# A change to a kernel

A Trainium2 kernel in raw Bass for eight cores. Each change is traced through the code before it is run; then its result is given, and at the end why.

## The inputs

From the reference program:

~~~python
D_MODEL = 2048
BATCH = 2
SEQ = 8192
DEPTH = 1
D_CONV = D_MODEL // 2
CONV_K = 31
D_SGU = D_MODEL // 2
SGU_GROUPS = 8
SGU_HEAD = D_SGU // SGU_GROUPS
CHUNK = 128
D_FF = 5632
FFN_K = 3
N_MOD = 6
D_IN = 2 * D_CONV + 2 * D_SGU + 2 * D_MODEL
EPS = 1e-6
def setup_inputs(seed: int = 0) -> dict:
    key = jax.random.key(seed)
    ks = jax.random.split(key, 24)
    L, D = DEPTH, D_MODEL
    n = lambda k, shape, s: jax.random.normal(k, shape, jnp.float32) * s
    return {
        "x": n(ks[0], (BATCH, SEQ, D), 1.0),
        "c": n(ks[1], (BATCH, D), 1.0),
        "w_ada": n(ks[2], (L, D, N_MOD * D), 0.5 * D ** -0.5),
        "b_ada": n(ks[3], (L, N_MOD * D), 0.01),
        "norm1_g": 1.0 + n(ks[4], (L, D), 0.02),
        "w_in": n(ks[5], (L, D, D_IN), D ** -0.5),
        "b_in": n(ks[6], (L, D_IN), 0.01),
        "conv_dw_w": n(ks[7], (L, CONV_K, D_CONV), CONV_K ** -0.5),
        "conv_dw_b": n(ks[8], (L, D_CONV), 0.01),
        "conv_ln_g": 1.0 + n(ks[9], (L, D_CONV), 0.02),
        "conv_ln_b": n(ks[10], (L, D_CONV), 0.01),
        "w_conv_out": n(ks[11], (L, D_CONV, D), D_CONV ** -0.5),
        "sgu_ln_g": 1.0 + n(ks[12], (L, D_SGU), 0.02),
        "sgu_ln_b": n(ks[13], (L, D_SGU), 0.01),
        "w_spatial": n(ks[14], (L, SGU_GROUPS, CHUNK, CHUNK), CHUNK ** -0.5),
        "b_spatial": 1.0 + n(ks[15], (L, SGU_GROUPS, CHUNK), 0.01),
        "w_sgu_out": n(ks[16], (L, D_SGU, D), D_SGU ** -0.5),
        "w_out": n(ks[17], (L, D, D), D ** -0.5),
        "norm2_g": 1.0 + n(ks[18], (L, D), 0.02),
        "w_up": n(ks[19], (L, D, 2 * D_FF), D ** -0.5),
        "ffn_dw_w": n(ks[20], (L, FFN_K, 2 * D_FF), FFN_K ** -0.5),
        "ffn_dw_b": n(ks[21], (L, 2 * D_FF), 0.01),
        "w_down": n(ks[22], (L, D_FF, D), D_FF ** -0.5),
        "final_g": 1.0 + n(ks[23], (D,), 0.02),
    }
~~~

## The kernel

This version passes the check below. Parts that the changes do not touch are left out, as marked.

~~~python
import numpy as np
from contextlib import ExitStack
import concourse.bass as bass
import concourse.mybir as mybir
from concourse.bass_utils import run_bass_kernel_spmd
F32 = mybir.dt.float32
BF16 = mybir.dt.bfloat16
AF = mybir.ActivationFunctionType
ALU = mybir.AluOpType
D = 2048
KC = 16
DC = 1024
CC = 8
CONV_K = 31
HALO = CONV_K - 1
EPS = 1e-6
NCORES = 8
SLOT_E = 4096
# ... lines 19 to 25 stand in the diff
    o = 0
# ... lines 27 to 30 left out
class Stretch:
    def __init__(self, h0, width, skip, glu0, own, ulens):
        self.h0, self.W = h0, width
        self.m0, self.M = skip, width - skip
        self.glu0, self.A = glu0, width - glu0
# ... lines 36 to 54 stand in the diff
        self.TM = 768
        self.nslot = 6
        self.ntmp = 5
        self.ndt = 3
# ... lines 59 to 66 left out
        self.at = {}
    def put(self, key, freed):
        b = self.i
        self.at[key] = (b, self.freed[b])
        self.freed[b] = freed
        self.i = (b + 1) % self.n
class Tally:
    def __init__(self, nc, st, known):
        self.nc, self.st, self.known = nc, st, known
# ... lines 76 to 80 left out
    def did(self, name, *key, by=1):
        self.n[name] = self.n.get(name, 0) + by
        self.seen[(name,) + key] = self.n[name]
        return self.sem(name), by
    def ev(self, name, *key):
        if self.known and (name,) + key not in self.known:
            raise KeyError((name,) + key)
        return self.sem(name), self.known.get((name,) + key, 1)
# ... lines 89 to 93 left out
    lo = hh * cfg.HK
# ... lines 95 to 105 left out
def plan_buffers(cfg):
    bank, tmp, dt, xb = Ring(8), Ring(cfg.ntmp), Ring(cfg.ndt), Ring(cfg.nxs)
# ... lines 108 to 115 left out
    def stats(t, which):
        for s in range(2):
            bank.put(("ms", t, which, s), ("std", t, which, s))
# ... lines 119 to 125 left out
    for t in range(n_st):
# ... lines 127 to 134 left out
        for vh in range(2):
            for n in range(cfg.st[t].chunks):
# ... lines 137 to 144 stand in the diff
                bank.put(("umm", t, g, s), ("ug", t, g, s))
                tmp.put(("gu", t, g, s), ("ub", t, g, s))
            for s in range(2):
# ... lines 148 to 156 stand in the diff
                bank.put(("gb", t, j, s), ("sb", t, j, s))
                bank.put(("ga", t, j, s), ("sa", t, j, s))
# ... lines 159 to 196 left out
def _build(cfg, known):
    FC, HK, TM, NTOK, NOUT = cfg.FC, cfg.HK, cfg.TM, cfg.NTOK, cfg.NOUT
    ST = cfg.st
    NST = len(ST)
    nc = bass.Bass("TRN2", target_bir_lowering=False, dynamic_dma_scratch_size=8192)
    voff, NV = vec_layout(cfg)
    BANK, TMP, DT, XS = plan_buffers(cfg)
    def din(name, shape):
        return nc.dram_tensor(name, list(shape), F32, kind="ExternalInput").ap()
    xd = din("xT", [128, KC, NTOK])
    vecs_d = din("vecs", [128, NV])
    bvbc_d = din("bvbc", [128, 1024])
# ... lines 209 to 215 stand in the diff
    w_so_d = din("w_so", [8, 128, SLOT_E // 2])
    w_out_d = din("w_out", [8, 128, SLOT_E])
# ... lines 218 to 221 left out
    with ExitStack() as st:
        def sb(name, shape, dt):
            return st.enter_context(nc.sbuf_tensor(name, list(shape), dt))
        T_ = Tally(nc, st, known)
# ... lines 226 to 242 stand in the diff
        wsp = G[:, 0:1024]
        bsp = G[:, 1024:2048]
# ... lines 245 to 267 stand in the diff
        banks = [st.enter_context(nc.psum_tensor(f"bank{i}", [128, 512], F32)) for i in range(8)]
        def V(name, j):
            o, _ = voff[name]
            return vecs[:, o + j:o + j + 1]
# ... lines 272 to 275 left out
        def bk(*key):
            return banks[BANK[key][0]]
        def tm(*key):
            return tmps[TMP[key][0]]
# ... lines 280 to 282 left out
            return ev(f"xs{XS[key][0]}", *key)
# ... lines 284 to 290 stand in the diff
        def _(pool):
            order = []
            held = [None] * cfg.nslot
            def load(pieces, until):
# ... lines 295 to 297 left out
                for at, src, n in pieces:
                    pool.dma_start(out=slots[s][:, at:at + n], in_=src).then_inc(
# ... lines 300 to 302 left out
            def ada(t, blocks):
                if t == 0:
# ... lines 305 to 311 stand in the diff
                    if j % 2 == 0:
                        load([(0, w_in_d[4 + j // 2], full)], ("gat", t, j + 1, 1))
# ... lines 314 to 341 left out
        def _(sp):
# ... lines 343 to 347 left out
            sp.dma_start(out=vecs[:], in_=vecs_d).then_inc(*did("c_vecs", by=16))
            for q in range(4):
                sp.dma_start(out=x[:, 4 * q:4 * q + 4, :], in_=xd[:, 4 * q:4 * q + 4, 0:TM]).then_inc(
                    *did(f"xin{q}", by=16))
            sp.dma_start(out=maskT, in_=mask_d).then_inc(*did("c_mask", by=16))
            sp.dma_start(out=wsp, in_=wsp_d).then_inc(*did("c_wsp", by=16))
            sp.dma_start(out=bsp, in_=bsp_d).then_inc(*did("c_bsp", by=16))
# ... lines 355 to 360 stand in the diff
                    sp.wait_ge(*ev("bfull_out"))
                    sp.dma_start(out=bvbc, in_=bvbc_d).then_inc(*did("bvbc", t, by=16))
                    sp.dma_start(out=bfull, in_=bfull_d).then_inc(*did("bfin", t, by=16))
                    p = ST[t - 1]
                    for q in range(4):
                        sp.wait_ge(*ev("fin", t - 1, 4 * q + 3))
# ... lines 367 to 372 stand in the diff
                if t + 1 < NST:
                    n_ = ST[t + 1]
# ... lines 375 to 385 left out
        def _(pe):
# ... lines 387 to 393 left out
            def bank(*key):
                b, freed = BANK[key]
                if freed:
                    pe.wait_ge(*ev(*freed))
                return banks[b]
            def mm(psap, pairs):
                n = len(pairs)
                for i, (l, r) in enumerate(pairs):
                    ins = pe.matmul(psap, lhsT=l, rhs=r, start=(i == 0), stop=(i == n - 1))
                return ins
# ... lines 404 to 412 left out
            def stats(t, which, src, cols, squared, halves=(0, 1)):
                for s in halves:
                    c0, n = cols[s]
                    b_ = bank("ms", t, which, s)
                    pe.wait_ge(*ev(*squared))
                    mm(b_[:, :n], [(onesD[:], src[:, k, c0:c0 + n]) for k in range(KC)]).then_inc(
                        *did("ms", t, which, s))
            pe.wait_ge(*ev("ones1"))
            for half in range(2):
                b_ = bank("wsum", half)
                pe.wait_ge(*ev("wsb", half * 4 + 3))
                for gg in range(4):
                    g = half * 4 + gg
                    ins = mm(b_[:, gg * 128:(gg + 1) * 128], [(ones1[:], wsb[:, g, :])])
# ... lines 427 to 433 stand in the diff
                for j in range(CC):
# ... lines 435 to 450 left out
                for vh in range(2):
                    wv = [wv256(slot()), wv256(slot())]
                    for n in range(s_.chunks):
                        b_ = bank("vmm", t, vh, n)
                        for bb in range(2):
                            ins = mm(b_[:, bb * 256:(bb + 1) * 256],
# ... lines 457 to 474 stand in the diff
                        wu = wv256(slot())
                    c = slice((g % 2) * 128, (g % 2 + 1) * 128)
                    for s, (c0, n) in enumerate(s_.uls):
                        lo = s_.m0 + c0
                        mm(bank("umm", t, g, s)[:, :n], [(wu[:, k, c], h[:, k, lo:lo + n]) for k in range(KC)]
                           ).then_inc(*did("umm", t, g, s))
                    for s, (c0, n) in enumerate(s_.uls):
                        b_ = bank("smm", t, g, s)
                        if g == 0 and s == 0:
                            pe.wait_ge(*ev("vn", t, s_.chunks - 1))
# ... lines 485 to 509 stand in the diff
                        wgb, wga = wv256(slot()), wv256(slot())
                        wcs = slot()[:, :].rearrange("p (h k c) -> p h k c", h=2, c=256)
                    c = slice((j % 2) * 128, (j % 2 + 1) * 128)
                    for s, (c0, n) in enumerate(s_.mix):
# ... lines 514 to 521 left out
                        mm(b_[:, :n], [(wcs[:, 1, k, c], ub[:, k, c0:c0 + n]) for k in range(CC)]).then_inc(
# ... lines 523 to 530 stand in the diff
                wo = {}
                for i, (j, s) in enumerate(order):
# ... lines 533 to 539 stand in the diff
                    for k in range(KC):
# ... lines 541 to 544 left out
                    ins.then_inc(*did("omm", t, j, s))
                for hh in range(2):
                    if hh == 1 and t + 1 < NST:
                        stats(t + 1, 0, S, ST[t + 1].nrm, ("sq", t + 1, 0, KC - 1, 1))
                    wu = {}
# ... lines 550 to 556 stand in the diff
                        for half, name in ((1, "upg"), (0, "upv")):
                            b_ = bank(name, t, jf, s)
# ... lines 559 to 584 left out
        def _(act):
# ... lines 586 to 590 left out
            def std(t, which, s, c0, n):
                act.wait_ge(*ev("ms", t, which, s))
                act.activation(out=rstd[:, c0:c0 + n], in_=bk("ms", t, which, s)[:, :n], func=AF.Sqrt,
                               bias=epsT[:], scale=1.0).then_inc(*did("std", t, which, s))
            def apply(t, which, k, s, shift, lo, n):
                act.wait_ge(*ev("nt", t, which, k, s))
                act.activation(out=h[:, k, lo:lo + n], in_=dts[DT["nt", t, which, k, s][0]][:, :n],
                               func=AF.Identity, bias=MOD(shift + k), scale=1.0).then_inc(
                    *did("h", t, which, k, s))
# ... lines 600 to 613 left out
            for t, s_ in enumerate(ST):
# ... lines 615 to 627 left out
                nT = s_.chunks
# ... lines 629 to 644 stand in the diff
                        act.wait_ge(*ev("umm", t, g, s))
# ... lines 646 to 665 stand in the diff
                        act.wait_ge(*ev("gb", t, j, s))
                        act.activation(out=sb_[:, :n], in_=bk("gb", t, j, s)[:, :n], func=AF.Sigmoid,
                                       bias=V("b_gb", j), scale=1.0).then_inc(*did("sb", t, j, s))
                        sa = tmp("sa", t, j, s)
                        act.wait_ge(*ev("ga", t, j, s))
                        act.activation(out=sa[:, :n], in_=bk("ga", t, j, s)[:, :n], func=AF.Sigmoid,
                                       bias=V("b_ga", j), scale=1.0).then_inc(*did("sa", t, j, s))
# ... lines 673 to 679 stand in the diff
                    act.wait_ge(*ev("x1", t, j, s))
# ... lines 681 to 687 stand in the diff
                        for half, name, o in ((1, "upg", "og"), (0, "upv", "ov")):
                            o_ = tmp(o, t, jf, s)
                            jj = half * FC + jf
                            act.wait_ge(*ev(name, t, jf, s))
                            act.activation(out=o_[:, :n], in_=bk(name, t, jf, s)[:, 2:n + 2], func=AF.Identity,
                                           bias=V("fdb", jj), scale=fd(jj, 2)).then_inc(*did(o + "0", t, jf, s))
# ... lines 694 to 722 left out
        def _(dve):
# ... lines 724 to 732 left out
            def scaled(t, which, k, s, src, g0, c0, n):
                d = dtmp("nt", t, which, k, s)
                dve.scalar_tensor_tensor(out=d[:, :n], in0=src, scalar=MOD(g0 + k),
                                         in1=rstd[:, c0:c0 + n], op0=ALU.mult, op1=ALU.mult).then_inc(
                    *did("nt", t, which, k, s))
            def ada(t, blocks):
                if t == 0:
                    for b in blocks:
                        dve.wait_ge(*ev("ada", b))
                        dve.tensor_tensor(out=dv[:, 2 * b:2 * b + 2], in0=bk("ada", b)[:, 0:2],
# ... lines 743 to 754 stand in the diff
                                         in1=rstd[:, 0:p.own], op0=ALU.mult, op1=ALU.mult).then_inc(
                    *did("fin", t, k))
# ... lines 757 to 763 stand in the diff
                dve.tensor_tensor(out=wsb[:, g, :], in0=wsp[:, g * 128:(g + 1) * 128], in1=maskT,
                                  op=ALU.mult).then_inc(*did("wsb", g))
# ... lines 766 to 790 left out
            for t, s_ in enumerate(ST):
                nT = s_.chunks
# ... lines 793 to 808 stand in the diff
                                    final(t - 1, n_fin)
# ... lines 810 to 812 left out
                            recip(t - 1, 2, s, c0, n)
# ... lines 814 to 820 stand in the diff
                    dve.wait_ge(*ev("yout", t - 1))
                for vh in range(2):
                    for n in range(nT):
                        dve.wait_ge(*ev("vmm", t, vh, n))
                        c = slice(vh * 512, (vh + 1) * 512)
                        dve.tensor_tensor(out=vall[:, n, c], in0=bk("vmm", t, vh, n)[:, :], in1=bvbc[:, c],
# ... lines 827 to 833 stand in the diff
                            dve.bn_stats(out=bnst[:, n - 1, 0:6], in_=vall[:, n - 1, 0:512])
# ... lines 835 to 837 left out
                dve.wait_ge(*ev("vg", t, nT - 1))
                dve.bn_stats(out=bnst[:, nT - 1, 0:6], in_=vall[:, nT - 1, 0:512])
                dve.bn_stats(out=bnst[:, nT - 1, 6:12], in_=vall[:, nT - 1, 512:1024]).then_inc(
                    *did("bns", t, nT - 1))
                dve.wait_ge(*ev("bns", t, nT - 1))
# ... lines 843 to 845 left out
                dve.reciprocal(out=bnmv[:, 0:nT, 2], in_=bnmv[:, 0:nT, 2]).then_inc(*did("vrstd", t))
                dve.wait_ge(*ev("vrstd", t))
                for n in range(nT):
# ... lines 849 to 863 stand in the diff
                        d = dtmp("t2", t, g, s)
                        b_ = bk("smm", t, g, s)
                        dve.wait_ge(*ev("smm", t, g, s))
# ... lines 867 to 875 stand in the diff
                            in0=b_[:, at:n].rearrange("p (q c) -> p q c", c=128), scalar=V("slg", g),
                            in1=bf.unsqueeze(1).broadcast_to([128, q, 128]), op0=ALU.mult, op1=ALU.add).then_inc(
                            *did("t2", t, g, s))
                        dve.wait_ge(*ev("t2", t, g, s))
                        dve.wait_ge(*ev("ug", t, g, s))
# ... lines 881 to 909 stand in the diff
                        sa, sb_ = tm("sa", t, j, s), tm("sb", t, j, s)
                        dve.wait_ge(*ev("sb", t, j, s))
                        dve.wait_ge(*ev("yb", t, j, s))
                        dve.tensor_tensor(out=sb_[:, :n], in0=sb_[:, :n], in1=bk("yb", t, j, s)[:, :n],
# ... lines 914 to 921 stand in the diff
                    ada(t, ADA_MRG.get(j, ()))
                if t == 0:
                    dve.wait_ge(*ev("mod", 39))
                    o, _ = voff["n2g"]
                    dve.scalar_tensor_tensor(out=dv[:, 112:128], in0=dv[:, 64:80], scalar=1.0,
                                             in1=vecs[:, o:o + KC], op0=ALU.add, op1=ALU.mult).then_inc(*did("g2p"))
                    dve.wait_ge(*ev("g2p"))
                order = out_order(cfg)
                for i, (j, s) in enumerate(order):
# ... lines 931 to 933 left out
# ... lines 934 to 940 stand in the diff
# ... lines 941 to 946 left out
                    dve.tensor_scalar(out=h[:, :, 0:2], in0=h[:, :, 0:2], scalar1=V("flag", 0), scalar2=None,
                                      op0=ALU.mult).then_inc(*did("hlead", t))
# ... lines 949 to 1001 left out
def _fm(v, n):
    return np.asarray(v, np.float32).reshape(n, 128).T
def prep_shared(cfg, inp):
    FC, HK, DFF = cfg.FC, cfg.HK, cfg.DFF
    f = lambda a: np.asarray(a, np.float32)
    sh = {}
# ... lines 1008 to 1019 left out
    sh["bvbc"] = np.ascontiguousarray(np.broadcast_to(b_in[3072:4096][None, :], (128, 1024)))
# ... lines 1021 to 1027 stand in the diff
        o, n = voff[name]
        assert arr.shape == (128, n), (name, arr.shape, n)
        vecs[:, o:o + n] = arr
# ... lines 1031 to 1034 left out
    put("b_agate", _fm(b_in[1024:2048], CC))
# ... lines 1036 to 1045 stand in the diff
    put("fdb", _fm(f(inp["ffn_dw_b"])[0], 2 * FC))
# ... lines 1047 to 1049 left out
def make_in_maps(cfg, inp):
    x = np.asarray(inp["x"], np.float32)
    c = np.asarray(inp["c"], np.float32)
    B, S, _ = x.shape
# ... lines 1054 to 1056 left out
    sh, voff = prep_shared(cfg, inp)
    in_maps = []
    for core in range(NCORES):
# ... lines 1060 to 1066 left out
        vecs = sh["vecs"].copy()
# ... lines 1068 to 1076 left out
def kernel(**inp):
    cfg = CFG
    x = np.asarray(inp["x"], np.float32)
    B, S, _ = x.shape
# ... lines 1081 to 1088 left out
    for core in range(NCORES):
# ... lines 1090 to 1093 left out
~~~

## The check

Each version is built for the chip and then run in the instruction-level simulator with its race detector on. The run must end, and the outputs must be finite and agree with the reference within bounds. A version can fail by a data race, a semaphore race, a deadlock, NaN or inf, wrong values, a read of memory that it has not written, or a refusal by the build. The simulator fills memory that was never written with NaN and refuses most reads of bytes that still belong to an earlier tile.

## Change 1, to the kernel above

~~~diff
--- before.py
+++ after.py
@@ -19,7 +19,7 @@
 def vec_layout(cfg):
     FC = cfg.FC
     items = [("n1g", KC), ("n2g", KC), ("fg", KC), ("b_aval", CC), ("b_agate", CC), ("b_u", CC),
-             ("b_ga", KC), ("b_gb", KC), ("cdw", CC * CONV_K), ("cdb", CC), ("clg", CC), ("clb", CC),
+             ("b_ga", KC), ("b_gb", KC), ("cdw4", CC * (CONV_K + 3) * 4), ("cdb4", 4 * CC), ("clg4", 4 * CC), ("clb4", 4 * CC),
              ("slg", CC), ("slb", CC), ("fdw", 2 * FC * 3), ("fdb", 2 * FC), ("bada", 96),
              ("flag", 1), ("cT", KC)]
     off = {}
@@ -36,19 +36,23 @@
         self.own, self.lead = own, self.M - own
         self.chunks = width // 128
         self.half = own // 2
-        self.glus = ((0, self.A // 2), (self.A // 2, self.A // 2))
+        g = -(-self.A // 8) * 4
+        self.glus = ((0, g), (g, self.A - g))
         self.mix = ((0, self.half + self.lead), (self.half + self.lead, self.half))
+        pre = self.lead - 2 if self.lead else 0
+        self.n2 = ((pre, self.mix[0][1] - pre), self.mix[1])
+        self.Q = self.M // 4
         self.nrm = ((0, width // 2), (width // 2, width // 2))
         self.uls = ((0, ulens[0]), (ulens[0], ulens[1]))
         self.fin = ((0, self.half), (self.half, self.half))
         self.h2 = 2 - self.lead
-        self.a0 = 30 - (skip - glu0)
+        self.q0 = 8 - (skip - glu0) // 4
 class Cfg:
     def __init__(self):
         self.DFF = 5632
         self.FC = self.DFF // 128
         self.HK = self.FC // 2
-        self.st = (Stretch(0, 768, 126, 96, 640, (386, 256)), Stretch(768, 768, 0, 0, 768, (384, 384)),
+        self.st = (Stretch(0, 768, 124, 92, 640, (388, 256)), Stretch(768, 768, 0, 0, 768, (384, 384)),
                    Stretch(1536, 640, 0, 0, 640, (384, 256)))
         self.NTOK = 2176
         self.NOUT = 2048
@@ -137,8 +141,8 @@
                 bank.put(("vmm", t, vh, n), ("vadd", t, vh, n))
             ada(t, ADA_V[vh])
         for j in range(CC):
-            for s in range(2):
-                bank.put(("cmm", t, j, s), ("ac", t, j, s))
+            for r in range(4):
+                bank.put(("cmm", t, j, r), ("ac", t, j, r))
             ada(t, ADA_CONV[j])
         for g in range(CC):
             for s in range(2):
@@ -148,9 +152,8 @@
                 bank.put(("smm", t, g, s), ("t2", t, g, s))
                 dt.put(("t2", t, g, s), ("ub", t, g, s))
             if g == 0:
-                for s in range(2):
-                    bank.put(("lnm", t, s), ("mean", t, s))
-                    bank.put(("lnq", t, s), ("var", t, s))
+                bank.put(("lnm", t), ("mean", t))
+                bank.put(("lnq", t), ("var", t))
             ada(t, ADA_U.get(g, ()))
         for j in range(KC):
             for s in range(2):
@@ -209,7 +212,8 @@
     bsp_d = din("bsp", [128, 1024])
     wsp_d = din("wspT", [128, 1024])
     mask_d = din("maskT", [128, 128])
-    ident_d = din("ident", [128, 128])
+    eye4_d = din("eye4", [128, 32])
+    onesp_d = din("ones_p", [128, 128])
     w_ada_d = din("w_ada", [48, 128, SLOT_E])
     w_in_d = din("w_in", [32, 128, SLOT_E])
     w_co_d = din("w_co", [8, 128, SLOT_E // 2])
@@ -226,17 +230,20 @@
         did, ev = T_.did, T_.ev
         X = sb("X", [128, KC * TM], F32)
         x = X[:, :].rearrange("p (k t) -> p k t", t=TM)
-        acb = X[:, 0:CC * TM].rearrange("p (c t) -> p c t", t=TM)
+        TQ = TM // 4
+        NG = 4 * CC
+        acb = X[:, 0:CC * TM].rearrange("p (g q) -> p g q", q=TQ)
         vall = X[:, 0:6 * 1024].rearrange("p (n c) -> p n c", c=1024)
         XB = X[:, CC * TM:].bitcast(BF16)
-        a2 = XB[:, 0:CC * TM].rearrange("p (c t) -> p c t", t=TM)
+        a2 = XB[:, 0:CC * TM].rearrange("p (c f q) -> p c f q", f=4, q=TQ)
         ub = XB[:, CC * TM:2 * CC * TM].rearrange("p (c t) -> p c t", t=TM)
-        dgs = [XB[:, i * CONV_K * 128:(i + 1) * CONV_K * 128].rearrange("p (k c) -> p k c", c=128) for i in range(3)]
+        NM = CONV_K + 3
+        DGE = NM * 128
         G = sb("G", [128, HK * TM // 2], F32)
         gbuf = G[:, :].bitcast(BF16).rearrange("p (c t) -> p c t", t=TM)
-        AW = HALO + TM
-        AWW = CC * AW // 2
-        abuf = G[:, 0:AWW].bitcast(BF16).rearrange("p (c t) -> p c t", t=AW)
+        AQ = 8 + TQ
+        AWW = CC * AQ * 2
+        abuf = G[:, 0:AWW].bitcast(BF16).rearrange("p (c f q) -> p c f q", f=4, q=AQ)
         vn = G[:, AWW:AWW + 3072].bitcast(BF16).rearrange("p (n c) -> p n c", c=1024)
         bvbc = G[:, AWW + 3072:AWW + 4096]
         bfull = G[:, AWW + 4096:AWW + 5120]
@@ -245,23 +252,31 @@
         maskT = G[:, 2048:2176]
         sq2 = G[:, HK * TM // 2 - KC * TM // 2:].bitcast(BF16).rearrange("p (k t) -> p k t", t=TM)
         h = sb("h", [128, KC, TM + 2], BF16)
-        S = sb("S", [128, KC, TM], BF16)
+        S_ = sb("S", [128, KC * TM], BF16)
+        S = S_[:, :].rearrange("p (k t) -> p k t", t=TM)
+        ac16 = S_[:, 0:CC * TM].rearrange("p (g q) -> p g q", q=TQ)
+        acsq = S_[:, CC * TM:].rearrange("p (g q) -> p g q", q=TQ)
+        a2p = ac16
+        DG_AT = (0, 1, 2, 0, 1, 0, 1, 0)
+        DG_BEFORE = (None, None, None, 0, 1, 3, 4, 5)
+        dgs = [d.rearrange("p (m f c) -> p m f c", f=4, c=32)
+               for d in (XB[:, 0:DGE], XB[:, DGE:2 * DGE], S_[:, KC * TM - DGE:])]
         slots = [sb(f"slot{i}", [128, SLOT_E], BF16) for i in range(cfg.nslot)]
-        tmps = [sb(f"tmp{i}", [128, 386], F32) for i in range(cfg.ntmp)]
-        dts = [sb(f"dt{i}", [128, 386], F32) for i in range(cfg.ndt)]
+        tmps = [sb(f"tmp{i}", [128, 388], F32) for i in range(cfg.ntmp)]
+        dts = [sb(f"dt{i}", [128, 388], F32) for i in range(cfg.ndt)]
         xs = [sb(f"xs{i}", [128, 386], F32) for i in range(cfg.nxs)]
         rstd = sb("rstd", [128, TM], F32)
-        mean = sb("mean", [128, TM], F32)
+        mean = sb("mean", [128, TQ], F32)
         vecs = sb("vecs_s", [128, NV], F32)
         dv = sb("dv", [128, 96 + 2 * KC], F32)
         wsb = sb("wsb", [128, CC, 128], BF16)
         onesD = sb("onesD", [128, 128], BF16)
-        onesC = sb("onesC", [128, 128], BF16)
+        onesP = sb("onesP", [128, 4, 32], BF16)
         ones1 = sb("ones1", [128, 128], BF16)
-        identb = sb("identb", [128, 128], BF16)
+        eye4 = sb("eye4_s", [128, 32], BF16)
         csb = sb("csb", [128, KC], BF16)
         hcar = sb("hcar", [128, KC, 2], BF16)
-        acar = sb("acar", [128, CC, HALO], BF16)
+        acar = sb("acar", [128, CC, 4, 8], BF16)
         bnst = sb("bnst", [128, 6, 12], F32)
         bnmv = sb("bnmv", [128, 6, 4], F32)
         epsT = sb("epsT", [128, 1], F32)
@@ -284,7 +299,7 @@
         def wv256(sl):
             return sl[:, :].rearrange("p (k c) -> p k c", c=256)
         o_bada = voff["bada"][0]
-        o_cdw = voff["cdw"][0]
+        o_cdw = voff["cdw4"][0]
         up0, up1 = up_order(cfg, 0), up_order(cfg, 1)
         block = st.enter_context(nc.Block())
         @block.gpsimd
@@ -305,7 +320,8 @@
                     for b in blocks:
                         load([(0, w_ada_d[b], SLOT_E)], ("ada", b))
             full, half = SLOT_E, SLOT_E // 2
-            pool.dma_start(out=identb[:], in_=ident_d).then_inc(*did("c_ident", by=16))
+            pool.dma_start(out=eye4[:], in_=eye4_d).then_inc(*did("c_eye", by=16))
+            pool.dma_start(out=onesP[:, :, :].rearrange("p f c -> p (f c)"), in_=onesp_d).then_inc(*did("onesP", by=16))
             ada(0, ADA_N1)
             for t in range(NST):
                 for j in range(CC):
@@ -355,6 +371,14 @@
             sp.dma_start(out=bvbc, in_=bvbc_d).then_inc(*did("bvbc", 0, by=16))
             sp.wait_ge(*ev("bfull", 1))
             sp.dma_start(out=bfull_d, in_=bfull).then_inc(*did("bfull_out", by=16))
+            def channels(t):
+                Q = ST[t].Q
+                for j in range(CC):
+                    for r in range(4):
+                        sp.wait_ge(*ev("a2p", t, 4 * j + r))
+                        for f in range(4):
+                            sp.dma_start(out=a2[32 * r:32 * r + 32, j, f, 0:Q],
+                                         in_=a2p[32 * f:32 * f + 32, 4 * j + r, 0:Q]).then_inc(*did("a2", t, by=16))
             for t, s_ in enumerate(ST):
                 if t > 0:
                     sp.wait_ge(*ev("dmm", t - 1, 1, KC - 1, 1))
@@ -367,6 +391,7 @@
                         sp.dma_start(out=yd[:, 4 * q:4 * q + 4, p.h0 + p.W - p.own - 128:p.h0 + p.W - 128],
                                      in_=x[:, 4 * q:4 * q + 4, p.lead:p.lead + p.own]).then_inc(
                             *did("yout", t - 1, by=16))
+                channels(t)
                 for j, s in out_order(cfg):
                     c0, n = s_.mix[s]
                     xload(("res", t, j, s), j, s_.h0 + s_.m0 + c0, n)
@@ -427,7 +452,6 @@
                 ins.then_inc(*did("wsum", half))
             pe.wait_ge(*ev("csb"))
             ada(0, ADA_N1[:8])
-            pe.wait_ge(*ev("onesC"))
             stats(0, 0, S, ST[0].nrm, ("sq", 0, 0, KC - 1))
             ada(0, ADA_N1[8:])
             for t, s_ in enumerate(ST):
@@ -457,18 +481,24 @@
                                      [(h[:, k, n * 128:(n + 1) * 128], wv[bb][:, k, :]) for k in range(KC)])
                         ins.then_inc(*did("vmm", t, vh, n))
                     ada(t, ADA_V[vh])
+                Q = s_.Q
                 for j in range(CC):
-                    for s, (c0, n) in enumerate(s_.mix):
-                        b_ = bank("cmm", t, j, s)
-                        if s == 0:
-                            pe.wait_ge(*ev("dg", t, j))
-                            if j == 0 and s_.lead:
-                                pe.wait_ge(*ev("aready", t))
-                            elif j == 0:
-                                pe.wait_ge(*ev("ahalo", t))
-                                pe.wait_ge(*ev("glu", t, CC - 1, 1))
-                        mm(b_[:, :n], [(dgs[j % 3][:, k, :], abuf[:, j, c0 + k:c0 + k + n]) for k in range(CONV_K)]
-                           ).then_inc(*did("cmm", t, j, s))
+                    cb = [bank("cmm", t, j, r) for r in range(4)]
+                    pe.wait_ge(*ev("dg", t, j))
+                    if j == 0 and s_.lead:
+                        pe.wait_ge(*ev("aready", t))
+                    elif j == 0:
+                        pe.wait_ge(*ev("ahalo", t))
+                        pe.wait_ge(*ev("glu", t, CC - 1, 1))
+                    for m in range(NM):
+                        for r in range(4):
+                            rows = slice(32 * r, 32 * r + 32)
+                            q = (m + 2) // 4
+                            ins = pe.matmul(cb[r][:, :Q],
+                                            lhsT=dgs[DG_AT[j]][rows, m, :, :].rearrange("p f c -> p (f c)"),
+                                            rhs=abuf[rows, j, (m + 2) % 4, q:q + Q], start=(m == 0),
+                                            stop=(m == NM - 1))
+                    ins.then_inc(*did("cmm", t, j))
                     ada(t, ADA_CONV[j])
                 for g in range(CC):
                     if g % 2 == 0:
@@ -485,25 +515,22 @@
                         at = 0
                         first = 0 if s_.lead else -1
                         if s == 0 and s_.lead:
-                            mm(b_[:, 0:2], [(vn[:, 0, g * 128:(g + 1) * 128], wsb[:, g, 126:128])])
-                            at = 2
+                            mm(b_[:, 0:4], [(vn[:, 0, g * 128:(g + 1) * 128], wsb[:, g, 124:128])])
+                            at = 4
                         for i in range((n - at) // 128):
                             ch = first + 1 + (3 * s) + i
                             ins = mm(b_[:, at:at + 128], [(vn[:, ch, g * 128:(g + 1) * 128], wsb[:, g, :])])
                             at += 128
                         ins.then_inc(*did("smm", t, g, s))
                     if g == 0:
-                        for s, (c0, n) in enumerate(s_.mix):
-                            b_ = bank("lnm", t, s)
-                            if s == 0:
-                                pe.wait_ge(*ev("acc", t, CC - 1))
-                            mm(b_[:, :n], [(onesC[:], S[:, j, c0:c0 + n]) for j in range(CC)]).then_inc(
-                                *did("lnm", t, s))
-                            b_ = bank("lnq", t, s)
-                            if s == 0:
-                                pe.wait_ge(*ev("acq", t, CC - 1))
-                            mm(b_[:, :n], [(onesC[:], S[:, CC + j, c0:c0 + n]) for j in range(CC)]).then_inc(
-                                *did("lnq", t, s))
+                        lnw = onesP[:, :, :].rearrange("p f c -> p (f c)")
+                        b_ = bank("lnm", t)
+                        pe.wait_ge(*ev("onesP"))
+                        pe.wait_ge(*ev("acc", t, CC - 1))
+                        mm(b_[:, :Q], [(lnw, ac16[:, i, 0:Q]) for i in range(NG)]).then_inc(*did("lnm", t))
+                        b_ = bank("lnq", t)
+                        pe.wait_ge(*ev("acq", t, CC - 1))
+                        mm(b_[:, :Q], [(lnw, acsq[:, i, 0:Q]) for i in range(NG)]).then_inc(*did("lnq", t))
                     ada(t, ADA_U.get(g, ()))
                 for j in range(KC):
                     if j % 2 == 0:
@@ -523,8 +550,8 @@
                             *did("yb", t, j, s))
                         b_ = bank("ya", t, j, s)
                         if j == 0 and s == 0:
-                            pe.wait_ge(*ev("a2", t, CC - 1))
-                        mm(b_[:, :n], [(wcs[:, 0, k, c], a2[:, k, c0:c0 + n]) for k in range(CC)]).then_inc(
+                            pe.wait_ge(*ev("a2", t))
+                        mm(b_[:, :n], [(wcs[:, 0, k, c], a2[:, k, :, c0 // 4:(c0 + n) // 4]) for k in range(CC)]).then_inc(
                             *did("ya", t, j, s))
                     ada(t, ADA_MRG.get(j, ()))
                 order = out_order(cfg)
@@ -533,7 +560,7 @@
                     if j // 2 not in wo:
                         wo[j // 2] = wv256(slot())
                     if i == len(order) - 5:
-                        stats(t, 1, sq2, s_.mix, ("sq", t, 1, KC - 1, 0), (0,))
+                        stats(t, 1, sq2, s_.n2, ("sq", t, 1, KC - 1, 0), (0,))
                     c = slice((j % 2) * 128, (j % 2 + 1) * 128)
                     c0, n = s_.mix[s]
                     b_ = bank("omm", t, j, s)
@@ -550,7 +577,7 @@
                     seen = set()
                     for i, (jf, s) in enumerate(up_order(cfg, hh)):
                         if hh == 0 and i == 1:
-                            stats(t, 1, sq2, s_.mix, ("sq", t, 1, KC - 1, 1), (1,))
+                            stats(t, 1, sq2, s_.n2, ("sq", t, 1, KC - 1, 1), (1,))
                         if jf not in wu:
                             wu[jf] = wv256(slot())
                         lo, n = s * s_.half, s_.half + 2
@@ -629,16 +656,18 @@
                 act.wait_ge(*ev("bna", t, nT - 1))
                 act.activation(out=bnmv[:, 0:nT, 2], in_=bnmv[:, 0:nT, 1], func=AF.Sqrt, bias=epsT[:],
                                scale=1.0).then_inc(*did("vstd", t))
+                Q = s_.Q
                 for j in range(CC):
-                    for s, (c0, n) in enumerate(s_.mix):
-                        act.wait_ge(*ev("cmm", t, j, s))
-                        if j == 0 and s == 0:
-                            act.wait_ge(*ev("vn", t, nT - 1))
-                        act.activation(out=acb[:, j, c0:c0 + n], in_=bk("cmm", t, j, s)[:, :n], func=AF.Identity,
-                                       bias=V("cdb", j), scale=1.0).then_inc(*did("ac", t, j, s))
-                    act.wait_ge(*ev("ac", t, j, 1))
-                    act.activation(out=S[:, CC + j, 0:s_.M], in_=acb[:, j, 0:s_.M], func=AF.Square).then_inc(
-                        *did("acq", t, j))
+                    act.wait_ge(*ev("cmm", t, j))
+                    if j == 0:
+                        act.wait_ge(*ev("vn", t, nT - 1))
+                    for r in range(4):
+                        act.activation(out=acb[:, 4 * j + r, 0:Q], in_=bk("cmm", t, j, r)[:, :Q],
+                                       func=AF.Identity, bias=V("cdb4", 4 * j + r), scale=1.0).then_inc(
+                            *did("ac", t, j, r))
+                    act.wait_ge(*ev("ac", t, j, 3))
+                    act.activation(out=acsq[:, 4 * j:4 * j + 4, 0:Q], in_=acb[:, 4 * j:4 * j + 4, 0:Q],
+                                   func=AF.Square).then_inc(*did("acq", t, j))
                 for g in range(CC):
                     for s, (c0, n) in enumerate(s_.uls):
                         gu = tmp("gu", t, g, s)
@@ -646,20 +675,17 @@
                         act.activation(out=gu[:, :n], in_=bk("umm", t, g, s)[:, :n], func=AF.Gelu,
                                        bias=V("b_u", g), scale=1.0).then_inc(*did("ug", t, g, s))
                     if g == 1:
-                        if t > 0:
-                            act.wait_ge(*ev("fin", t - 1, KC - 1))
-                        for s, (c0, n) in enumerate(s_.mix):
-                            act.wait_ge(*ev("lnm", t, s))
-                            act.activation(out=mean[:, c0:c0 + n], in_=bk("lnm", t, s)[:, :n],
-                                           func=AF.Identity).then_inc(*did("mean", t, s))
-                        for s, (c0, n) in enumerate(s_.mix):
-                            act.wait_ge(*ev("var", t, s))
-                            act.activation(out=rstd[:, c0:c0 + n], in_=rstd[:, c0:c0 + n], func=AF.Sqrt,
-                                           bias=epsT[:], scale=1.0).then_inc(*did("lstd", t, s))
+                        act.wait_ge(*ev("lnm", t))
+                        act.activation(out=mean[:, 0:Q], in_=bk("lnm", t)[:, :Q], func=AF.Identity).then_inc(
+                            *did("mean", t))
+                        act.wait_ge(*ev("var", t))
+                        act.activation(out=rstd[:, 0:Q], in_=rstd[:, 0:Q], func=AF.Sqrt, bias=epsT[:],
+                                       scale=1.0).then_inc(*did("lstd", t))
                 for j in range(CC):
                     act.wait_ge(*ev("lt", t, j))
-                    act.activation(out=a2[:, j, 0:s_.M], in_=acb[:, j, 0:s_.M], func=AF.Silu, bias=V("clb", j),
-                                   scale=V("clg", j)).then_inc(*did("a2", t, j))
+                    for i in range(4 * j, 4 * j + 4):
+                        act.activation(out=a2p[:, i, 0:Q], in_=acb[:, i, 0:Q], func=AF.Silu, bias=V("clb4", i),
+                                       scale=V("clg4", i)).then_inc(*did("a2p", t, i))
                 for j in range(KC):
                     for s, (c0, n) in enumerate(s_.mix):
                         sb_ = tmp("sb", t, j, s)
@@ -673,7 +699,7 @@
                 order = out_order(cfg)
                 for i, (j, s) in enumerate(order):
                     if i == len(order) - 5:
-                        std(t, 1, 0, *s_.mix[0])
+                        std(t, 1, 0, *s_.n2[0])
                         if t == 0:
                             act.wait_ge(*ev("mod", 31))
                     c0, n = s_.mix[s]
@@ -681,7 +707,7 @@
                     act.activation(out=sq2[:, j, c0:c0 + n], in_=x[:, j, c0:c0 + n], func=AF.Square).then_inc(
                         *did("sq", t, 1, j, s))
                     for k in NRM2_A.get(i - len(order), ()):
-                        apply(t, 1, k, 0, 48, s_.h2, s_.mix[0][1])
+                        apply(t, 1, k, 0, 48, s_.h2 + s_.n2[0][0], s_.n2[0][1])
                 for hh in range(2):
                     for i, (jf, s) in enumerate(up_order(cfg, hh)):
                         n = s_.half
@@ -743,12 +769,13 @@
                                           in1=vecs[:, o_bada + 2 * b:o_bada + 2 * b + 2], op=ALU.add).then_inc(
                             *did("mod", b))
             def conv_build(t, j):
-                wj = vecs[:, o_cdw + j * CONV_K:o_cdw + (j + 1) * CONV_K]
-                if j >= 3:
-                    dve.wait_ge(*ev("cmm", t, j - 3, 1))
+                wj = vecs[:, o_cdw + j * NM * 4:o_cdw + (j + 1) * NM * 4]
+                if DG_BEFORE[j] is not None:
+                    dve.wait_ge(*ev("cmm", t, DG_BEFORE[j]))
                 dve.tensor_tensor(
-                    out=dgs[j % 3][:, :, :], in0=identb[:, :].unsqueeze(1).broadcast_to([128, CONV_K, 128]),
-                    in1=wj.unsqueeze(2).broadcast_to([128, CONV_K, 128]), op=ALU.mult).then_inc(*did("dg", t, j))
+                    out=dgs[DG_AT[j]].rearrange("p m f c -> p (m f) c"),
+                    in0=eye4[:, :].unsqueeze(1).broadcast_to([128, NM * 4, 32]),
+                    in1=wj.unsqueeze(2).broadcast_to([128, NM * 4, 32]), op=ALU.mult).then_inc(*did("dg", t, j))
             def final(t, k):
                 p = ST[t]
                 dve.scalar_tensor_tensor(out=x[:, k, p.lead:p.M], in0=x[:, k, p.lead:p.M], scalar=V("fg", k),
@@ -757,7 +784,6 @@
             dve.memset(epsT[:], EPS).then_inc(*did("epsT"))
             dve.memset(onesD[:], 1.0 / D).then_inc(*did("onesD"))
             dve.memset(ones1[:], 1.0).then_inc(*did("ones1"))
-            dve.memset(onesC[:], 1.0 / DC).then_inc(*did("onesC"))
             dve.wait_ge(*ev("c_mask"))
             dve.wait_ge(*ev("c_wsp"))
             for g in range(CC):
@@ -793,16 +819,19 @@
                 if t > 0:
                     dve.wait_ge(*ev("dmm", t - 1, 1, KC - 1, 1))
                     dve.wait_ge(*ev("acar", t - 1))
-                    dve.tensor_copy(out=abuf[:, :, 0:HALO], in_=acar[:]).then_inc(*did("ahalo", t))
+                    dve.tensor_copy(out=abuf[:, :, :, 0:8].rearrange("p c f q -> p (c f) q"),
+                                    in_=acar[:, :, :, :].rearrange("p c f q -> p (c f) q")).then_inc(*did("ahalo", t))
                 n_fin = 0
                 for j in range(CC):
                     for s, (c0, n) in enumerate(s_.glus):
                         dve.wait_ge(*ev("sig", t, j, s))
                         dve.wait_ge(*ev("val", t, j, s))
-                        lo = s_.a0 + c0
-                        dve.scalar_tensor_tensor(out=abuf[:, j, lo:lo + n], in0=bk("val", t, j, s)[:, :n],
-                                                 scalar=V("b_aval", j), in1=tm("sg", t, j, s)[:, :n], op0=ALU.add,
-                                                 op1=ALU.mult).then_inc(*did("glu", t, j, s))
+                        lo = s_.q0 + c0 // 4
+                        dve.scalar_tensor_tensor(
+                            out=abuf[:, j, :, lo:lo + n // 4],
+                            in0=bk("val", t, j, s)[:, :n].rearrange("p (q f) -> p f q", f=4), scalar=V("b_aval", j),
+                            in1=tm("sg", t, j, s)[:, :n].rearrange("p (q f) -> p f q", f=4), op0=ALU.add,
+                            op1=ALU.mult).then_inc(*did("glu", t, j, s))
                         if t > 0 and j > 0:
                             for _ in range(2):
                                 if n_fin < KC:
@@ -814,7 +843,8 @@
                     ada(t, ADA_GLU.get(j, ()))
                 if s_.lead:
                     dve.wait_ge(*ev("glu", t, CC - 1, 1))
-                    dve.tensor_scalar(out=abuf[:, :, 0:32], in0=abuf[:, :, 0:32], scalar1=V("flag", 0), scalar2=None,
+                    pre = abuf[:, :, :, 0:9].rearrange("p c f q -> p (c f) q")
+                    dve.tensor_scalar(out=pre, in0=pre, scalar1=V("flag", 0), scalar2=None,
                                       op0=ALU.mult).then_inc(*did("aready", t))
                 dve.wait_ge(*ev("bvbc", t))
                 if t > 0:
@@ -827,7 +857,7 @@
                                           op=ALU.add).then_inc(*did("vadd", t, vh, n))
                         if vh == 0 and n < 3:
                             if n == 0 and t == 0:
-                                dve.wait_ge(*ev("c_ident"))
+                                dve.wait_ge(*ev("c_eye"))
                             conv_build(t, n)
                         if vh == 1 and n > 0:
                             dve.wait_ge(*ev("vg", t, n - 1))
@@ -849,15 +879,18 @@
                     dve.tensor_scalar(out=vn[:, n, :], in0=vall[:, n, :], scalar1=bnmv[:, n, 0:1],
                                       scalar2=bnmv[:, n, 2:3], op0=ALU.subtract, op1=ALU.mult
                                       ).then_inc(*did("vn", t, n))
+                Q = s_.Q
                 for j in range(CC):
                     if j + 3 < CC:
                         conv_build(t, j + 3)
-                    dve.wait_ge(*ev("ac", t, j, 1))
-                    dve.tensor_copy(out=S[:, j, 0:s_.M], in_=acb[:, j, 0:s_.M]).then_inc(*did("acc", t, j))
+                    dve.wait_ge(*ev("ac", t, j, 3))
+                    dve.tensor_copy(out=ac16[:, 4 * j:4 * j + 4, 0:Q], in_=acb[:, 4 * j:4 * j + 4, 0:Q]).then_inc(
+                        *did("acc", t, j))
                     ada(t, ADA_CONV[j])
                 if t + 1 < NST:
-                    e = s_.a0 + s_.A
-                    dve.tensor_copy(out=acar[:], in_=abuf[:, :, e - HALO:e]).then_inc(*did("acar", t))
+                    dve.tensor_copy(out=acar[:, :, :, :].rearrange("p c f q -> p (c f) q"),
+                                    in_=abuf[:, :, :, Q:Q + 8].rearrange("p c f q -> p (c f) q")).then_inc(
+                        *did("acar", t))
                 dve.wait_ge(*ev("bfin", t) if t > 0 else ev("bfull_out"))
                 for g in range(CC):
                     for s, (c0, n) in enumerate(s_.uls):
@@ -867,9 +900,9 @@
                         at = 0
                         bf = bfull[:, g * 128:(g + 1) * 128]
                         if s == 0 and s_.lead:
-                            dve.scalar_tensor_tensor(out=d[:, 0:2], in0=b_[:, 0:2], scalar=V("slg", g),
-                                                     in1=bf[:, 126:128], op0=ALU.mult, op1=ALU.add)
-                            at = 2
+                            dve.scalar_tensor_tensor(out=d[:, 0:4], in0=b_[:, 0:4], scalar=V("slg", g),
+                                                     in1=bf[:, 124:128], op0=ALU.mult, op1=ALU.add)
+                            at = 4
                         q = (n - at) // 128
                         dve.scalar_tensor_tensor(
                             out=d[:, at:n].rearrange("p (q c) -> p q c", c=128),
@@ -881,29 +914,27 @@
                         dve.tensor_tensor(out=ub[:, g, c0:c0 + n], in0=d[:, :n], in1=tm("gu", t, g, s)[:, :n],
                                           op=ALU.mult).then_inc(*did("ub", t, g, s))
                     if g == 1:
-                        for s, (c0, n) in enumerate(s_.mix):
-                            r = rstd[:, c0:c0 + n]
-                            dve.wait_ge(*ev("mean", t, s))
-                            dve.tensor_tensor(out=r, in0=mean[:, c0:c0 + n], in1=mean[:, c0:c0 + n],
-                                              op=ALU.mult).then_inc(*did("msq", t, s))
-                            dve.wait_ge(*ev("msq", t, s))
-                            dve.wait_ge(*ev("lnq", t, s))
-                            dve.tensor_tensor(out=r, in0=bk("lnq", t, s)[:, :n], in1=r, op=ALU.subtract).then_inc(
-                                *did("var", t, s))
+                        r = rstd[:, 0:Q]
+                        dve.wait_ge(*ev("mean", t))
+                        dve.tensor_tensor(out=r, in0=mean[:, 0:Q], in1=mean[:, 0:Q], op=ALU.mult).then_inc(
+                            *did("msq", t))
+                        dve.wait_ge(*ev("msq", t))
+                        dve.wait_ge(*ev("lnq", t))
+                        dve.tensor_tensor(out=r, in0=bk("lnq", t)[:, :Q], in1=r, op=ALU.subtract).then_inc(
+                            *did("var", t))
                     if g == 2:
-                        for s, (c0, n) in enumerate(s_.mix):
-                            r = rstd[:, c0:c0 + n]
-                            dve.wait_ge(*ev("lstd", t, s))
-                            dve.reciprocal(out=r, in_=r).then_inc(*did("lrstd", t, s))
-                        dve.wait_ge(*ev("lrstd", t, 1))
-                    if g >= 3:
-                        for j in {3: (0, 1), 4: (2, 3), 5: (4, 5), 6: (6,), 7: (7,)}[g]:
-                            a = acb[:, j, 0:s_.M]
-                            dve.tensor_tensor(out=a, in0=a, in1=mean[:, 0:s_.M], op=ALU.subtract).then_inc(
-                                *did("ls", t, j))
+                        r = rstd[:, 0:Q]
+                        dve.wait_ge(*ev("lstd", t))
+                        dve.reciprocal(out=r, in_=r).then_inc(*did("lrstd", t))
+                        dve.wait_ge(*ev("lrstd", t))
+                    if g >= 2:
+                        for j in {2: (0,), 3: (1, 2), 4: (3, 4), 5: (5, 6), 6: (7,), 7: ()}[g]:
+                            a = acb[:, 4 * j:4 * j + 4, 0:Q]
+                            dve.tensor_tensor(out=a, in0=a, in1=mean[:, 0:Q].unsqueeze(1).broadcast_to([128, 4, Q]),
+                                              op=ALU.subtract).then_inc(*did("ls", t, j))
                             dve.wait_ge(*ev("ls", t, j))
-                            dve.tensor_tensor(out=a, in0=a, in1=rstd[:, 0:s_.M], op=ALU.mult).then_inc(
-                                *did("lt", t, j))
+                            dve.tensor_tensor(out=a, in0=a, in1=rstd[:, 0:Q].unsqueeze(1).broadcast_to([128, 4, Q]),
+                                              op=ALU.mult).then_inc(*did("lt", t, j))
                     ada(t, ADA_U.get(g, ()))
                 for j in range(KC):
                     for s, (c0, n) in enumerate(s_.mix):
@@ -914,8 +945,9 @@
                                           op=ALU.mult).then_inc(*did("myb", t, j, s))
                         dve.wait_ge(*ev("sa", t, j, s))
                         dve.wait_ge(*ev("ya", t, j, s))
-                        dve.tensor_tensor(out=sa[:, :n], in0=sa[:, :n], in1=bk("ya", t, j, s)[:, :n],
-                                          op=ALU.mult).then_inc(*did("mya", t, j, s))
+                        by4 = sa[:, :n].rearrange("p (q f) -> p q f", f=4)
+                        dve.tensor_tensor(out=by4, in0=by4, in1=bk("ya", t, j, s)[:, :n].rearrange(
+                            "p (f q) -> p q f", f=4), op=ALU.mult).then_inc(*did("mya", t, j, s))
                         dve.wait_ge(*ev("mya", t, j, s))
                         dve.tensor_tensor(out=S[:, j, c0:c0 + n], in0=sa[:, :n], in1=sb_[:, :n],
                                           op=ALU.add).then_inc(*did("mrg", t, j, s))
@@ -934,7 +966,7 @@
                     dve.scalar_tensor_tensor(out=x[:, j, c0:c0 + n], in0=bk("omm", t, j, s)[:, :n],
                                              scalar=MOD(32 + j), in1=xb("res", t, j, s)[:, 0:n], op0=ALU.mult,
                                              op1=ALU.add).then_inc(*did("x1", t, j, s))
-                    c1, n1 = s_.mix[0]
+                    c1, n1 = s_.n2[0]
                     if i == len(order) - 5:
                         recip(t, 1, 0, c1, n1)
                         if not s_.lead:
@@ -1021,7 +1053,8 @@
     sh["bsp"] = np.ascontiguousarray(np.broadcast_to(f(inp["b_spatial"])[0].reshape(1, 1024), (128, 1024)))
     sh["wspT"] = np.ascontiguousarray(f(inp["w_spatial"])[0].transpose(2, 0, 1).reshape(128, 1024))
     sh["maskT"] = np.ascontiguousarray(np.triu(np.ones((128, 128), np.float32)))
-    sh["ident"] = np.ascontiguousarray(np.eye(128, dtype=np.float32))
+    sh["eye4"] = np.ascontiguousarray(np.tile(np.eye(32, dtype=np.float32), (4, 1)))
+    sh["ones_p"] = np.ascontiguousarray(np.kron(np.eye(4, dtype=np.float32), np.full((32, 32), 1.0 / DC, np.float32)))
     voff, NV = vec_layout(cfg)
     vecs = np.zeros((128, NV), np.float32)
     def put(name, arr):
@@ -1036,10 +1069,15 @@
     put("b_u", _fm(b_in[2048:3072], CC))
     put("b_ga", _fm(b_in[4096:6144], KC))
     put("b_gb", _fm(b_in[6144:8192], KC))
-    put("cdw", np.ascontiguousarray(f(inp["conv_dw_w"])[0].reshape(CONV_K, CC, 128).transpose(2, 1, 0)).reshape(128, CC * CONV_K))
-    put("cdb", _fm(f(inp["conv_dw_b"])[0], CC))
-    put("clg", _fm(f(inp["conv_ln_g"])[0], CC))
-    put("clb", _fm(f(inp["conv_ln_b"])[0], CC))
+    w = f(inp["conv_dw_w"])[0]
+    w4 = np.zeros((CONV_K + 3, 4, DC), np.float32)
+    for t in range(4):
+        w4[t:t + CONV_K, t] = w
+    put("cdw4", np.ascontiguousarray(w4.reshape((CONV_K + 3) * 4, CC, 128).transpose(2, 1, 0)).reshape(128, -1))
+    by32 = lambda v: np.tile(f(v)[0].reshape(4 * CC, 32).T, (4, 1))
+    put("cdb4", by32(inp["conv_dw_b"]))
+    put("clg4", by32(inp["conv_ln_g"]))
+    put("clb4", by32(inp["conv_ln_b"]))
     put("slg", _fm(f(inp["sgu_ln_g"])[0], CC))
     put("slb", _fm(f(inp["sgu_ln_b"])[0], CC))
     put("fdw", np.ascontiguousarray(f(inp["ffn_dw_w"])[0].reshape(3, 2 * FC, 128).transpose(2, 1, 0)).reshape(128, 2 * FC * 3))
~~~

### Trace

1. Hunks in order.
 - `vec_layout`: `cdw4` (1088 columns), `cdb4`, `clg4`, `clb4` (32 each).
 - `Stretch`: glu split by 4, `n2`, `Q`, `q0`; stretch 0 now has skip 124, glu0 92, ulens (388, 256).
 - `plan_buffers`: four `cmm` banks per j, one `lnm`, one `lnq`.
 - Inputs: `eye4`, `ones_p` replace `ident`.
 - SBUF views: `acb`, `a2`, `abuf` by phase; `ac16`, `acsq`, `a2p`, `dgs[2]` inside `S_`.
 - Pool: loads the two new constants. SP: `channels(t)`, 128 DMAs on `a2`.
 - PE: 34x4 row-tiled conv matmuls, LN sums, `ya` with a phase-split rhs, `n2` stats.
 - ACT: `ac`, `acq`, mean, lstd, `a2p`; the `fin` wait goes. DVE: build, glu, halo, LN, merge. Host: packed vectors.

2. Shapes of stretch 0. M=644, Q=161, A=676, g=ceil(676/8)*4=340, so glus are 340 and 336. lead=4, mix=((0,324),(324,320)), n2=((2,322),(324,320)). q0=8-32/4=0; the glu fills quads 0..168, which is 8+161. Stretches 1 and 2 give Q=192 and 160, q0=8. Every length divides by 4. The widest tmp is 388, matching the new buffers.

3. Is the conv index right? Output 4Q'+f needs a[4Q'+f+k-30]. With `w4[t:t + CONV_K, t] = w`, m=k+f, and the abuf position is 4Q'+m+2, so phase (m+2)%4, quad Q'+(m+2)//4: exactly the rhs. At m=33 the last read ends at quad 8+Q, at most 200=AQ. `dgs` row 32r+c has eye*weight, landing in partition 32f+c. `by32` tiles the bias the same way. The arithmetic agrees.

4. Are the row tiles legal? Operands start at partitions 0, 32, 64, 96 on both sides, and each r writes its own bank. The Trainium skill's TensorE page lists those starts for row tiles and says matmuls finish in program order, so one `did("cmm", t, j)` on the last covers all four; its PSUM page forbids different row tiles in one bank at once, and `cb[r]` are four consecutive ring entries. `start=(m == 0)` clears only its own bank. Next use waits `ac`.

5. Do the dg buffers collide? DGE=34*128=4352. Slots 0 and 1 are XB 0..8703, slot 2 is S_ 7936..12287.
 - Slot reuse: j=3 waits cmm 0, j=4 waits 1, j=5 (slot 0) waits 3, j=6 waits 4, j=7 waits 5. Each is the slot's last reader.
 - `acsq` starts at 6144; group 9 reaches 7936, which is j=2. ACT writes acsq j=2 only after `cmm` 2, the only reader of slot 2. Groups of j=0,1 end at 7680.
 - Building slot 2 follows `vmm(t,0,2)`, behind the stats matmuls that read S, and behind the previous stretch's omm.
 - ub starts at XB 6144 inside slot 1; the first ub follows `smm(t,0)`, after every cmm on PE.
 - a2 over slots 0 and 1: `a2p` follows `lt`, which follows lnq, hence all conv matmuls.

6. Could DVE deadlock, now that build 5 waits for cmm 3 at loop j=2? PE needs dg 3 (built at j=0), banks, and `ada(ADA_CONV[2])` in between. ACT frees conv banks without DVE, the `vn` wait being over. With up to four ada blocks per j, the eight-back entries of cmm 3 are cmm 1, ada 1 or cmm 2; ada 1 was finished by DVE at j=1. Only five or more blocks would close a cycle; the `ADA_CONV` table is left out, but five per conv step in 48 blocks spread over many tables would be unusual.

7. LN. `onesP` is block diagonal over phase groups with 1/1024; 32 groups times 32 channels give 1024 terms. PE waits `onesP`, `acc` 7, `acq` 7. ACT takes mean at g=1, DVE msq and var at g=1, ACT lstd, DVE reciprocal at g=2, which precedes the first `lt`. Each step has its wait. lnm is freed by `mean`, lnq by `var`, both before their ring entries return at g=2.

8. The removed `fin` wait: ACT wrote mean and rstd. rstd's first new write is `msq` on DVE, which waits for `mean`, behind lnm and `acc` 7, a DVE increment later than `fin`; ACT's lstd follows `var`. The old mean readers (`msq` and `ls`) precede `lt(t-1,7)`, for which ACT had waited. Nothing is exposed.

9. a2 movement. SP waits `a2p` per group, and moves partitions 32f of group 4j+r to partitions 32r, phase f: channel order is right. Each stretch adds 128*16=2048 and `ev("a2", t)` records the final sum, so an early fill cannot satisfy it; the next stretch's transfers lie far behind PE's wait. `mrg` overwrites `a2p` bytes only after `ya`, behind that wait. SP's place before the `res` loads holds back no input that a2p needs: bvbc, bfin and yout are issued earlier.

10. Merge. rhs is [128,4,81] for n=324, so the bank holds (f q) order; `"p (f q) -> p q f"` undoes it against sa's (q f). The rhs is 3-D against a flat output; counts are equal. The Trainium skill does not say that such forms differ.

11. Carry and lead. acar takes quads Q..Q+7, the last 32 positions. The flag covers quads 0..8: 32 halo and 4 lead. smm takes columns 124:128 and starts chunks at 4. h2+2=0, so n2 lands at h column 0; half 1 starts at 322 either way. Remaining norm2 code is left out.

12. Space. G: 3200+3072+1024+1024=8320 of 8448. SBUF growth: vecs +3648, tmps and dts +64, acar +32, mean -2304, identity -192: +1248 bytes. Excluding xs the total is about 209032 against 221184 with the 8192 scratch, so seven xs of 1544 fit; `nxs` is not printed. Pool's fp32-to-bf16 loads are casts on SWDGE, which is allowed.

13. Nothing followed to a failure. The riskiest access is `dgs[2]` under `acsq`, closed by `act.wait_ge(*ev("cmm", t, j))`. Residual doubt lies with unseen `nxs` and left-out users of renamed events. A pass is expected.

Verdict before the run: it passes the check (chance of passing: 77 in 100).

### Result

The version passed the check. It also gave the right result on a Trainium2 chip.

## Why change 1 passed

A near version failed with a data race:

~~~text
PsumBankConflict: PSUM bank conflict (core 0): Activation READ(bank6) and the earlier PE WRITE(bank6) both use PSUM bank 6, partitions 0-31, and nothing orders them: the earlier instruction is PE instruction #1941 and engine Activation is only synchronized with PE instructions through #1776.
Prior Instruction I-3929 :  PE Matmult out=[dt.float32@bank6_set+192:[[512, 128], [1, 161]]] in=[dt.bfloat16@G_set+1408:[[16896, 32], [1, 161]], dt.bfloat16@X_set+20864:[[24576, 32], [1, 128]]] start_tensor_calc=False stop_tensor_calc=True tile_size=(32, 128) tile_position=(0, 0) 
[cut]
~~~

From that version to this one:

~~~diff
--- before.py
+++ after.py
@@ -142,7 +142,6 @@
             ada(t, ADA_V[vh])
         for j in range(CC):
-            if j % 2 == 0:
-                for r in range(4):
-                    bank.put(("cmm", t, j // 2, r), ("ac", t, j + 1, r))
+            for r in range(4):
+                bank.put(("cmm", t, j, r), ("ac", t, j, r))
             ada(t, ADA_CONV[j])
         for g in range(CC):
@@ -485,6 +484,5 @@
                 Q = s_.Q
                 for j in range(CC):
-                    if j % 2 == 0:
-                        cb = [bank("cmm", t, j // 2, r) for r in range(4)]
+                    cb = [bank("cmm", t, j, r) for r in range(4)]
                     pe.wait_ge(*ev("dg", t, j))
                     if j == 0 and s_.lead:
@@ -493,10 +491,9 @@
                         pe.wait_ge(*ev("ahalo", t))
                         pe.wait_ge(*ev("glu", t, CC - 1, 1))
-                    at = (j % 2) * TQ
                     for m in range(NM):
                         for r in range(4):
                             rows = slice(32 * r, 32 * r + 32)
                             q = (m + 2) // 4
-                            ins = pe.matmul(cb[r][:, at:at + Q],
+                            ins = pe.matmul(cb[r][:, :Q],
                                             lhsT=dgs[DG_AT[j]][rows, m, :, :].rearrange("p f c -> p (f c)"),
                                             rhs=abuf[rows, j, (m + 2) % 4, q:q + Q], start=(m == 0),
@@ -665,7 +662,6 @@
                     if j == 0:
                         act.wait_ge(*ev("vn", t, nT - 1))
-                    at = (j % 2) * TQ
                     for r in range(4):
-                        act.activation(out=acb[:, 4 * j + r, 0:Q], in_=bk("cmm", t, j // 2, r)[:, at:at + Q],
+                        act.activation(out=acb[:, 4 * j + r, 0:Q], in_=bk("cmm", t, j, r)[:, :Q],
                                        func=AF.Identity, bias=V("cdb4", 4 * j + r), scale=1.0).then_inc(
                             *did("ac", t, j, r))
~~~

The riskiest place is the PSUM handoff of the convolution: PE starts channel block j+1 while Activation still drains block j. It holds because `bank.put(("cmm", t, j, r), ("ac", t, j, r))` and `cb = [bank("cmm", t, j, r) for r in range(4)]` give each block four ring entries of its own. The next writer of each bank, even if that is the next block, waits for the `ac` that emptied it.

The near version put two blocks into one bank, at `at = (j % 2) * TQ`, and claimed banks only for even j. The odd block wrote beside the even block's result with no `ac` wait.

The message fits exactly. The write is at `bank6_set+192`, which is TQ. `G_set+1408` is abuf j=1, phase 3, quad 8 (800+600+8). `X_set+20864` is slot 1 at m=33 (12288+4352+4224). So PE instruction #1941 is block 1's last tap for r=0. The Activation read is likely block 0's `ac`; #1776 is likely the matmul that signalled `cmm` 0.

Deciding rule: two engines may not touch one bank and 32-partition quadrant unordered, even at disjoint columns. The message states the conflict; the Trainium skill's PSUM page states the rule and measured disjoint-column collisions. The near version on a chip: not run. The passing version also gave the right result on a chip.

The trace in hindsight. The forecast was right. Step 4 decided it: separate banks for each r, and "Next use waits `ac`". It did not spell out the overlap of PE's next block with Activation's drain, which the near run exposes. One sentence of step 2 is too wide: "Every length divides by 4" does not hold for the 322 of `n2`, and it need not, because the norm2 views are not split by phase. Recounted and correct: Q=161, the glu's 169 quads, DGE=4352, 128 DMAs giving 2048, G's 8320 of 8448, and the 1248-byte growth with its 209032-byte total. Steps 6, 7 and 12 leaned on left-out lines: step 6 on `ADA_CONV`, step 7 on `ADA_U` for when the LN banks return, step 12 on `nxs`. The pass settles these for this configuration: no deadlock and no lack of space. It also settles step 10's doubt about the three-dimensional `rhs`.

To carry over. When a change repacks matmul results into PSUM banks, check for each bank and quadrant that no engine still drains an earlier result while PE writes the next one, because disjoint columns do not separate them.
